# A change to a kernel

A Trainium2 kernel in raw Bass. Each change is traced through the code before it is run; then its result is given, and at the end why.

## The inputs

From the reference program:

~~~python
D_MODEL = 2048
BATCH = 1
SEQ = 256
DEPTH = 1
CHUNK = 64
Q_BLOCK = 128
MIX_WIDTH = D_MODEL
EPS = 1e-6
MLA_HEADS = 8
MLA_Q_LORA = 512
MLA_KV_LORA = 256
MLA_NOPE = 128
MLA_ROPE = 64
MLA_V = 128
ROPE_BASE = 10000.0
SB_HEADS = 8
SB_DIM = 64
FOX_HEADS = 8
FOX_DIM = 64
IN_SIZES = (MLA_Q_LORA, MLA_KV_LORA, MLA_ROPE, 3 * SB_HEADS * SB_DIM, 3 * FOX_HEADS * FOX_DIM, FOX_HEADS)
IN_WIDTH = MLA_Q_LORA + MLA_KV_LORA + MLA_ROPE + 3 * SB_HEADS * SB_DIM + 3 * FOX_HEADS * FOX_DIM + FOX_HEADS
OUT_SIZES = (MLA_HEADS * MLA_V, SB_HEADS * SB_DIM, FOX_HEADS * FOX_DIM)
D_FF = 4 * D_MODEL
kernel_name = 'hybrid_mla_stickbreak_fox_block'
_drawn_inputs = setup_inputs
def setup_inputs(seed: int = 0) -> dict:
    key = jax.random.key(seed)
    ks = jax.random.split(key, 20)
    n = jax.random.normal
    f32 = jnp.float32
    L, D = DEPTH, D_MODEL
    return {
        'x': n(ks[0], (BATCH, SEQ, D), f32),
        'c': n(ks[1], (BATCH, D), f32),
        'w_ada': n(ks[2], (L, D, 6 * D), f32) * (0.5 * D ** -0.5),
        'b_ada': n(ks[3], (L, 6 * D), f32) * 0.01,
        'norm_mix': 1.0 + 0.02 * n(ks[4], (L, D), f32),
        'w_in': n(ks[5], (L, D, IN_WIDTH), f32) * D ** -0.5,
        'q_norm': 1.0 + 0.02 * n(ks[6], (L, MLA_Q_LORA), f32),
        'w_uq': n(ks[7], (L, MLA_Q_LORA, MLA_HEADS * (MLA_NOPE + MLA_ROPE)), f32) * MLA_Q_LORA ** -0.5,
        'kv_norm': 1.0 + 0.02 * n(ks[8], (L, MLA_KV_LORA), f32),
        'w_ukv': n(ks[9], (L, MLA_KV_LORA, MLA_HEADS * (MLA_NOPE + MLA_V)), f32) * MLA_KV_LORA ** -0.5,
        'b_forget': 0.1 * n(ks[10], (L, FOX_HEADS), f32),
        'out_norm': 1.0 + 0.02 * n(ks[11], (L, MIX_WIDTH), f32),
        'w_out': n(ks[12], (L, MIX_WIDTH, D), f32) * MIX_WIDTH ** -0.5,
        'norm_ffn': 1.0 + 0.02 * n(ks[13], (L, D), f32),
        'w_ff1': n(ks[14], (L, D, D_FF), f32) * D ** -0.5,
        'w_ff2': n(ks[15], (L, D_FF, D), f32) * D_FF ** -0.5,
        'final_norm': 1.0 + 0.02 * n(ks[16], (D,), f32),
    }
def setup_inputs(seed=0):
    import zlib
    import numpy as np
    out = dict(_drawn_inputs(seed))
    spreads = {}
    factors = {'b_ada': 2.997,
     'norm_mix': 8.0,
     'q_norm': 8.0,
     'kv_norm': 8.0,
     'b_forget': 8.0,
     'out_norm': 21.845,
     'norm_ffn': 16.76,
     'final_norm': 24.563}
    for name, (base, spread) in spreads.items():
        noise = np.random.default_rng([zlib.crc32(name.encode()), seed]).standard_normal(out[name].shape)
        drawn = base * np.exp(spread * noise) if base else spread * noise
        out[name] = __import__('jax').numpy.asarray(drawn.astype(out[name].dtype))
    for name, factor in factors.items():
        out[name] = (out[name] * factor).astype(out[name].dtype)
    return out
~~~

## The kernel

This version passes the check below. Parts that the changes do not touch are left out, as marked.

~~~python
from contextlib import ExitStack
import numpy as np
import concourse.bass as bass
from concourse import mybir
P = 128
D, S, FF = 2048, 256, 8192
EPS = 1e-6
KT = D // P
H, QL, KVL, NOPE, ROPE, VD = 8, 512, 256, 128, 64, 128
DH = 64
CHUNK, ROPE_BASE = 64, 10000.0
MASKED = -1e30
BW = 512
UK = 2
UC = UK * BW
RING = 4
# ... lines 17 to 19 left out
U_UQ, U_UKV = 3 * (QL // P // UK), 4 * (KVL // P // UK)
U_LAT = U_UQ + U_UKV
LAT_ENDS = [1, 3, 5, 6, 7, 8, 9]
U_OUT = (D // BW) * (KT // UK)
HALF = FF // 2 // P
U_FF1 = (FF // 2 // BW) * (KT // UK)
U_FF2 = (D // BW) * (HALF // UK)
# ... lines 27 to 29 left out
UNITS = B_FF + 2 * (U_FF1 + U_FF2)
ADA = 4
SH_A, SC_A, G_A, SH_M, SC_M, G_M = range(6)
PARTS = (1, 1, 2, 2, 2)
PART_AT = (0, 1, 2, 4, 6, 8)
# ... lines 35 to 38 left out
def ada_of(a):
    if A_GA <= a < A_GM:
        m, half = (a - A_GA, 1) if a < A_X else (a - A_X, 0) if a < A_OUT else (a - A_X - 24, 1)
        return (G_A, SH_M, SC_M)[m // KT], m % KT, half
    pair, side, half = a // 4, a % 2, a % 4 // 2
    if a < A_GA:
        return (SC_A, SH_A)[side], pair, half
    return G_M, pair % 8 * 2 + side, half
# ... lines 47 to 53 left out
USE_FF1A, USE_FF2A, USE_FF1B, USE_FF2B, USE_END = 47, 55, 59, 67, 71
READY_XS, READY_ROT, READY_FFN, READY_END = 1, 2, 3, 4
R_MIX, R_CQ, R_CKV, R_O, R_FFN = 0, 8, 10, 11, 19
C_C, C_B, C_MIX, C_FFN, C_OUT, C_FIN, C_QN, C_KVN, C_BF, C_ONE, C_ID = np.cumsum(
    [0, D // P, 6 * KT, KT, KT, KT, KT, QL // P, KVL // P, 1, P]).tolist()
C_END = C_ID + P
K_ROT, K_COS, K_SIN, K_TRI, K_NEG, K_SEL, K_BF = np.cumsum([0, P, S, S, P, P, H]).tolist()
K_END = K_BF + 4 * P // 2
# ... lines 62 to 64 left out
AT_SB, AT_FX, AT_ML = 0, H, 2 * H
LAT_OF = ((0, 1), (2, 3), (4, 5), (6,), (7,), (8,), (9,))
# ... lines 67 to 80 left out
def hybrid_block(nc, xt_in, cols_in, consts_in, w_ada, weights, out):
    ctx = ExitStack()
    with ctx:
        def sb(name, shape, dt=F32, at=ctx):
            return at.enter_context(nc.sbuf_tensor(name, shape, dt))
        def sem(name):
            return ctx.enter_context(nc.semaphore(name))
        raw = sb("raw", [P, RING, UK, BW])
        w_hi = sb("w_hi", [P, RING, UK, BW], F32R)
        w_lo = sb("w_lo", [P, RING, UK, BW], F32R)
        xT = sb("xT", [P, KT, S])
        ada = sb("ada", [P, ADA, D // 2])
        c_rep = sb("c_rep", [P, D])
        tmp = sb("tmp", [P, 4, S])
        tmp2 = sb("tmp2", [P, 4, S])
        cols = sb("cols", [P, C_END])
        mod = sb("mod", [P, 6, KT])
        c_act = sb("c_act", [P, KT])
# ... lines 99 to 105 stand in the diff
        hss = sb("hss", [P, 2, HEADS])
        hy = sb("hy", [P, 2, HEADS])
        ht = sb("ht", [P, 2, HEADS])
        mx = sb("mx", [P, SOFT, 2])
        with ExitStack() as r:
            q_nope = sb("q_nope", [P, H, S], F32, r)
            k_nope = sb("k_nope", [P, H, S], F32, r)
            q_rope = sb("q_rope", [P, H // 2, S], F32, r)
            foxA = sb("foxA", [P, S], F32, r)
            foxG = sb("foxG", [P, S], F32, r)
# ... lines 116 to 122 stand in the diff
                qk = sb("qk", [P, 16, S], F32, v)
# ... lines 124 to 130 stand in the diff
            with ExitStack() as v:
                lat = sb("lat", [P, 6, 2, S], F32R, v)
            with ExitStack() as v:
                free = sb("free", [P, 3 * 1024], F32, v)
                pt = sb("pt", [P, 2, 3 * P], F32, v)
                el = sb("el", [P, 2, 3 * P], F32, v)
                sp = sb("sp", [P, 2, 3 * P], F32, v)
        act = sb("act", [P, HALF, 2, S], F32R)
        ssq = sb("ssq", [P, 4, S])
        sq = sb("sq", [P, 4, S])
        squares = (tmp, tmp2, sq, ssq)
        rope_raw = tmp
# ... lines 143 to 146 left out
        packed = consts[:, K_BF:K_END].bitcast(BF16)
# ... lines 148 to 150 left out
        probs = [scratch(tmp)[:, i * 384:i * 384 + 384] for i in range(2)]
        ps = [ctx.enter_context(nc.psum_tensor(f"ps{i}", [P, 4, 512], F32)) for i in range(2)]
        ld_cols, ld_const, ld_out = sem("ld_cols"), sem("ld_const"), sem("ld_out")
        ld_x = [sem(f"ld_x{i}") for i in range(4)]
        raw_full = [sem(f"raw_full{i}") for i in range(RING)]
        ada_full = [sem(f"ada_full{i}") for i in range(ADA)]
        hi_done = sem("hi_done")
        lo_pool, lo_vec = sem("lo_pool"), sem("lo_vec")
        unit_used = sem("unit_used")
        psum_ready = sem("psum_ready")
        psum_free = sem("psum_free")
# ... lines 162 to 165 left out
        t_done = sem("t_done")
        lat_summed = sem("lat_summed")
        one_added = sem("one_added")
        gain_ready = sem("gain_ready")
        zeroed = sem("zeroed")
        x_new = sem("x_new")
        sq_done = sem("sq_done")
        ssq_done = sem("ssq_done")
# ... lines 174 to 180 stand in the diff
        forget_step = sem("forget_step")
        neg_f_ready = sem("neg_f_ready")
        fox_filled = sem("fox_filled")
        fox_b_ready = sem("fox_b_ready")
        q_scaled = sem("q_scaled")
        kr_term, kr_turned, rope_turned, latent_read = sem("kr_term"), sem("kr_turned"), sem("rope_turned"), sem("latent_read")
        newton = sem("newton")
        ln_step = sem("ln_step")
# ... lines 189 to 200 left out
        def split(use):
            if USE_OUT <= use < USE_FFN:
                return (ps[0][:, 2:4, :], ps[1][:, 0:2, :])[(use - USE_OUT) % 2]
            return ps[use % 2][:, 0:2, :]
        def quarters(banks):
            return banks.rearrange("p b (h t) -> p (b h) t", h=2)
        def set_of(use):
            return quarters(split(use))
        latents = ps[0][:, 0:2, :]
        def in_use(p, b):
            return USE_IN + 8 * p + b + (1 if USE_IN + 8 * p + b >= USE_LST else 0)
        def lo_ready(u):
            return (lo_pool, u + 1) if u < B_FF else (lo_vec, u - B_FF + 1)
        crep_ps = [ps[h][:, 2:4, :].rearrange("p b n -> p (b n)") for h in range(2)]
# ... lines 215 to 221 left out
        def part_psum(b, use):
            return split(use) if b in V_BLOCKS else set_of(use)
        def ada_in_part(p, b):
            if p + 1 == len(PARTS):
                return range(A_GA + 3 * b, A_GA + 3 * b + 3)
            first, n = 8 * PART_AT[p + 1], 8 * PARTS[p + 1]
            over = 7 if PARTS[p] == 1 else 6
            return range(first + min(n, -(-n * b // over)), first + min(n, -(-n * (b + 1) // over)))
        def scaled(n):
            return n - 16 if n >= R_FFN else n - 8
        def z_bank(i):
            return ps[1][:, i % 3, :]
        def score_bank(j):
            return (ps[1][:, 0, :], ps[1][:, 1, :], ps[0][:, 0, :])[j % 3]
        def out_group(j):
            return j // 4 if j < H else 2 + (j - H) // 2
        def group_bank(g):
            return ps[1][:, 2 + g % 2, :]
        def soft_place(j):
            return AT_FX + j
        def late_bank(pair):
            return ps[0][:, 1, :] if pair < 4 else ps[0][:, pair % 2, :]
        @block.sync
        def _(sp):
            def load_unit(u):
                slot = u % RING
                if u >= RING:
                    sp.wait_ge(*lo_ready(u - RING))
                sp.dma_start(raw[:, slot, :, :].rearrange("p k n -> p (k n)"),
                             weights[u, :, :]).then_inc(raw_full[slot], 16)
            def load_ada(a):
                slot = a % ADA
                if a >= ADA:
                    sp.wait_ge(ada_done, a - ADA + 1)
                sp.dma_start(ada[:, slot, :], w_ada[a, :, :]).then_inc(ada_full[slot], 16)
            sp.dma_start(cols[:, :], cols_in).then_inc(ld_cols, 16)
            load_ada(0)
            for b in range(4):
                sp.dma_start(xT[:, 4 * b:4 * b + 4, :].rearrange("p k t -> p (k t)"),
                             xt_in[:, 4 * b * S:(4 * b + 4) * S]).then_inc(ld_x[b], 16)
            for a in range(1, ADA):
                load_ada(a)
            load_unit(0)
            for a in range(ADA, 8):
                load_ada(a)
            for u in range(1, RING):
                load_unit(u)
# ... lines 269 to 275 stand in the diff
                    for _ in range(n):
                        load_unit(u)
                        u += 1
            ahead = A_X
            for t in range(STEPS):
                while ahead < ada_at(t).stop + ADA:
                    load_ada(ahead)
                    ahead += 1
                for v in LAT_OF[t - 1] if 1 <= t < H else (-4, -3, -2, -1) if t == 0 else ():
# ... lines 285 to 294 left out
            for j in range(4):
                sp.wait_ge(result_ready, 4 * j + 4)
                src = (tmp, tmp2, sq, ssq)[j]
                sp.dma_start(out[:, 4 * j * S:(4 * j + 4) * S], scratch(src)).then_inc(ld_out, 16)
            sp.wait_ge(ld_out, 64)
        @block.scalar
        def _(sc):
            def hi(u0, step, it, j):
                slot = (u0 + j) % RING
                sc.wait_ge(raw_full[slot], 16 * ((u0 + j) // RING + 1) + (16 * step // RING) * it)
                if u0 + j >= RING:
                    sc.wait_ge(unit_used, u0 + j - RING + 1 + step * it)
                sc.activation(w_hi[:, slot, :, :], raw[:, slot, :, :], ACT.Copy).then_inc(hi_done, 1)
            def square(blocks, it, blk, added):
                sc.wait_ge(x_new, 4 * blocks + 8 * it)
                if added:
                    sc.wait_ge(ssq_done, added)
                sc.activation(sq[:, :, :], xT[:, blk:blk + 4, :], ACT.Square).then_inc(sq_done, 1)
            def square_tiles(blocks, added):
                sc.wait_ge(ssq_done, added)
                for n in range(4):
                    sc.wait_ge(x_new, 4 * blocks - 3 + n)
                    sc.activation(sq[:, n, :], xT[:, KT - 4 + n, :], ACT.Square).then_inc(sq_done, 1)
# ... lines 318 to 322 left out
            def mix_operand(j):
                sc.wait_ge(gain_ready, j + 1)
                sc.wait_ge(*((xn_first, 1) if j < 2 else (xn_rest, j // 2)))
                if j >= 2:
                    sc.wait_ge(op_lo, j - 1)
                else:
                    sc.wait_ge(psum_ready, READY_XS)
                for k in range(2):
                    ins = sc.activation(tmp[:, 2 * (j % 2) + k, :], xn[:, 2 * j + k, :], ACT.Identity,
                                        bias=mod[:, SH_A, 2 * j + k:2 * j + k + 1],
                                        scale=gain[:, 2 * j + k:2 * j + k + 1])
                ins.then_inc(t_done, 1)
                sc.wait_ge(t_done, j + 1)
                sc.activation(hT[:, 2 * j:2 * j + 2, 0, :], tmp[:, 2 * (j % 2):2 * (j % 2) + 2, :],
                              ACT.Copy).then_inc(op_hi, 1)
            def operand_hi(n, dst, bias):
                sc.wait_ge(t_ready, scaled(n) + 1)
                t = tmp[:, 2 * (n % 2):2 * (n % 2) + 2, :]
                if bias is None:
                    sc.activation(dst[:, :, 0, :], t, ACT.Copy).then_inc(op_hi, 1)
# ... lines 343 to 347 left out
            sc.activation(c_act[:, :], cols[:, C_C:C_C + KT], ACT.Exp, scale=-1.0).then_inc(silu_step, 1)
            for b in range(4):
                sc.wait_ge(ld_x[b], 16)
                sc.activation(squares[b][:, :, :], xT[:, 4 * b:4 * b + 4, :], ACT.Square).then_inc(sq_done, 1)
            hi(0, 0, 0, 0)
            rough(1)
            for u in range(1, RING):
# ... lines 355 to 357 left out
            for p, n in enumerate(PARTS):
                for b in range(BLOCKS):
# ... lines 360 to 364 left out
                    elif b == 3:
                        sc.wait_ge(part_done, 8 * p + 2)
                        sc.activation(sq[:, :, :], pT[:, T_CQ:T_CQ + 4, :], ACT.Square).then_inc(sq_done, 1)
                        sc.activation(tmp2[:, 0:2, :], pT[:, T_CKV:T_CKV + 2, :], ACT.Square).then_inc(sq_done, 1)
# ... lines 369 to 372 left out
                    if p + 1 == len(PARTS) and b == 4:
# ... lines 374 to 380 left out
                        sc.activation(qk[:, 0:4, :], qk[:, 0:4, :], ACT.Copy, scale=DH ** -0.5).then_inc(q_scaled, 1)
                    if p + 1 == len(PARTS) and b == 7:
                        sc.wait_ge(part_done, 8 * p + 6)
                        sc.activation(qk[:, 8:12, :], qk[:, 8:12, :], ACT.Copy, scale=DH ** -0.5).then_inc(q_scaled, 1)
# ... lines 385 to 387 left out
                    if p == 0:
                        sc.wait_ge(unit_used, b + 1)
                        sc.activation(part_dest(b), part_psum(b, in_use(0, b)), ACT.Copy).then_inc(part_done, 1)
                        sc.wait_ge(part_done, b + 1)
                        sc.sem_inc(psum_free, 1)
            operand_hi(R_CQ + 2, lat[:, 4:6, :, :], None)
            sc.wait_ge(forget_step, 6)
            sc.activation(foxG[32:32 + H, :], foxA[0:H, :], ACT.Copy, scale=-1.0).then_inc(neg_f_ready, 1)
            dests = [q_nope[:, 0:4, :], q_nope[:, 4:8, :], rope_raw[:, :, :], k_nope[:, 0:4, :],
                     k_nope[:, 4:8, :], v_mla[:, :, 0:BW], v_mla[:, :, BW:2 * BW]]
            def read_latent(n):
                sc.wait_ge(unit_used, B_LAT + LAT_OF[n][-1] + 1)
# ... lines 400 to 428 left out
            def copy_pt(j):
                sc.wait_ge(probs_turned, j + 1)
                sc.wait_ge(out_ready, H - 1 + j)
                sc.activation(pt[:, j % 2, :], score_bank(j)[:, 0:3 * P], ACT.Copy).then_inc(probs_copied, 1)
            def square_outputs(n):
# ... lines 434 to 439 left out
                sc.activation(scratch(tmp2).rearrange("p (q c) -> p q c", q=2), o_tok[:, :, c:c + BW],
# ... lines 441 to 446 left out
            def out_hi(pair):
                sc.wait_ge(out_turned, pair + 1)
                for k in range(2):
                    kt = (2 * pair + k + 8) % KT
                    dst = oT[:, kt - 8, 0, :] if pair < 4 else hT[:, kt, 0, :]
                    ins = sc.activation(dst, late_bank(pair)[:, k * S:(k + 1) * S], ACT.Copy,
                                        scale=cols[:, C_OUT + kt:C_OUT + kt + 1])
                ins.then_inc(op_hi, 1)
# ... lines 455 to 490 left out
            sc.activation(crep_ps[1], c_rep[:, D // 2:D], ACT.Copy).then_inc(c_back, 1)
# ... lines 492 to 500 left out
                if j in (13, 17, 25):
                    b = (13, 17, 25).index(j)
                    square(b + 1, 0, 4 * b, b)
            square_tiles(4, 3)
            rough(3)
            for j in range(8):
                if j == 0:
                    sc.wait_ge(ada_done, A_GM)
                operand_hi(R_FFN + j, hT[:, 2 * j:2 * j + 2, :, :], mod[:, SH_M, 2 * j:2 * j + 2])
            for half in range(2):
                base = B_FF + half * (U_FF1 + U_FF2)
                use1 = (USE_FF1A, USE_FF1B)[half]
                for it in range(4):
                    for b in range(2):
# ... lines 515 to 522 stand in the diff
                def down(it, last=False):
                    for b in range(2):
                        for j in range(16):
                            if not (last and b == 1 and j >= 16 - LAG):
                                hi(base + U_FF1 + LAG, 32, it, 16 * b + j)
                        if last and b == 1:
                            square_tiles(12, 6)
                        elif half == 1:
                            square(8 + b + 1, it, 4 * b + 8 * it, 3 + b + 2 * it)
                if half == 0:
                    for it in range(2):
                        down(it)
                else:
                    down(0)
                    down(1, last=True)
            rough(4)
        @block.gpsimd
        def _(gp):
            def add_squares(n):
                gp.wait_ge(sq_done, n)
                gp.tensor_tensor(ssq[:, :, :], ssq[:, :, :], sq[:, :, :], ALU.add).then_inc(ssq_done, 1)
            def lo(u):
                slot = u % RING
                gp.wait_ge(hi_done, u + 1)
                gp.tensor_tensor(w_lo[:, slot, :, :], raw[:, slot, :, :],
                                 w_hi[:, slot, :, :].bitcast(F32), ALU.subtract).then_inc(lo_pool, 1)
            for u in range(U_IN):
                lo(u)
                if u in (3, 11, 15):
                    b = (3, 11, 15).index(u) + 1
                    gp.wait_ge(rstd_ready, 1)
                    gp.tensor_tensor(xn[:, 4 * b:4 * b + 4, :], xT[:, 4 * b:4 * b + 4, :],
                                     rstd[:, 0, :].unsqueeze(1).to_broadcast([P, 4, S]),
                                     ALU.mult).then_inc(xn_rest, 1)
# ... lines 557 to 564 left out
            def fox_operand(n):
                if n >= 2:
                    gp.wait_ge(scores_done, H + n - 1)
                gp.tensor_scalar(foxB[:, n % 2, :], foxG[:, :], consts[:, K_SEL + n:K_SEL + n + 1], None,
                                 ALU.mult).then_inc(fox_b_ready, 1)
            cos4 = consts[:, K_COS:K_COS + S].unsqueeze(1).to_broadcast([P, 4, S])
# ... lines 571 to 578 left out
            gp.tensor_tensor(q_rope[:, :, :], rope_raw[:, :, :], cos4, ALU.mult).then_inc(rope_term, 1)
# ... lines 580 to 583 left out
            gp.tensor_tensor(q_rope[:, :, :], q_rope[:, :, :], tmp2[:, :, :], ALU.add).then_inc(rope_done, 1)
            for n in range(2, H):
                fox_operand(n)
            for n, at in enumerate((AT_SB, AT_FX)):
                gp.wait_ge(head_scaled, n + 1)
                for q in range(2):
                    o = o_tok[:, q, H * VD + n * BW:H * VD + (n + 1) * BW].rearrange("p (h d) -> p h d", d=DH)
                    gp.tensor_tensor(o, o, hss[:, q, at:at + H].unsqueeze(2).to_broadcast([P, H, DH]),
                                     ALU.mult).then_inc(normed, 1)
# ... lines 593 to 605 left out
        def _(ve):
            def lo(u):
                slot = u % RING
                ve.wait_ge(hi_done, u + 1)
                ve.tensor_tensor(w_lo[:, slot, :, :], raw[:, slot, :, :],
                                 w_hi[:, slot, :, :].bitcast(F32), ALU.subtract).then_inc(lo_vec, 1)
            def ada_tile(a):
                slot = a % ADA
# ... lines 614 to 623 left out
                ve.wait_ge(ada_full[slot], 16 * (a // ADA + 1))
# ... lines 625 to 633 left out
            def invert(n, halves=1):
                y, t, r = y0[:, 0:halves, :], tmp2[:, 0:halves, :], rstd[:, 0:halves, :]
                ve.wait_ge(root_done, n)
                ve.scalar_tensor_tensor(out=t, in0=y, scalar=-0.5, in1=y, op0=ALU.mult,
                                        op1=ALU.mult).then_inc(newton, 1)
                ve.wait_ge(newton, 2 * n - 1)
                ve.tensor_tensor(t, t, r, ALU.mult).then_inc(newton, 1)
                ve.wait_ge(newton, 2 * n)
                ve.scalar_tensor_tensor(out=r, in0=t, scalar=1.5, in1=y, op0=ALU.add,
                                        op1=ALU.mult).then_inc(rstd_ready, 1)
                ve.wait_ge(rstd_ready, n)
            def make_gain(g, c, k0, n, last):
                ve.wait_ge(ada_done, last + 1)
                ve.tensor_tensor(gain[:, k0:k0 + n], mod[:, g, k0:k0 + n], cols[:, c + k0:c + k0 + n],
                                 ALU.mult).then_inc(gain_ready, 1)
            def slot_of(n):
                return tmp[:, 2 * (n % 2):2 * (n % 2) + 2, :]
            def scaled_pair(n, src, g, half):
                if n >= 2:
                    ve.wait_ge(op_lo, n - 1)
                for k in range(2):
                    ins = ve.scalar_tensor_tensor(out=slot_of(n)[:, k, :], in0=src[:, k, :], scalar=g[:, k:k + 1],
                                                  in1=rstd[:, half, :], op0=ALU.mult, op1=ALU.mult)
                ins.then_inc(t_ready, 1)
            def operand_lo(n, dst, bias):
                ve.wait_ge(op_hi, n + 1)
                if bias is None:
                    ve.tensor_tensor(dst[:, :, 1, :], slot_of(n), dst[:, :, 0, :].bitcast(F32),
                                     ALU.subtract).then_inc(op_lo, 1)
                else:
                    for k in range(2):
                        ins = ve.scalar_tensor_tensor(out=dst[:, k, 1, :], in0=slot_of(n)[:, k, :],
                                                      scalar=bias[:, k:k + 1], in1=dst[:, k, 0, :].bitcast(F32),
                                                      op0=ALU.add, op1=ALU.subtract)
                    ins.then_inc(op_lo, 1)
# ... lines 669 to 672 left out
            def add_block(p, b):
                use, dst = in_use(p, b), part_dest(b)
                if p == 1 and b == 0:
                    ve.wait_ge(psum_free, USE_IN + 9)
                ve.wait_ge(part_done, 8 if p == 1 else 8 * (p - 1) + b + 1)
                ve.wait_ge(unit_used, 8 * PART_AT[p] + PARTS[p] * (b + 1))
                ve.tensor_tensor(dst, dst, part_psum(b, use), ALU.add).then_inc(part_done, 1)
                ve.wait_ge(part_done, 8 * p + b + 1)
                ve.sem_inc(psum_free, 1)
            def gate_block(use, used, step, blocks, blk, g, it):
                ve.wait_ge(unit_used, used + step * it)
                for n in range(4):
                    x = xT[:, blk + n, :]
                    ins = ve.scalar_tensor_tensor(out=x, in0=set_of(use)[:, n, :], scalar=mod[:, g, blk + n:blk + n + 1],
                                                  in1=x, op0=ALU.mult, op1=ALU.add).then_inc(x_new, 1)
                ve.wait_ge(x_new, 4 * blocks + 4 + 8 * it)
                ve.sem_inc(psum_free, 1)
            ve.sem_inc(psum_free, 1)
            ve.wait_ge(ld_cols, 16)
            for n, g in enumerate((SC_A, SC_M)):
                ve.tensor_scalar(plus_one[:, n * KT:(n + 1) * KT], cols[:, C_B + KT * g:C_B + KT * g + KT], 1.0, None,
                                 ALU.add).then_inc(one_added, 1)
            ve.wait_ge(silu_step, 1)
            den = small[:, 0:KT]
            ve.tensor_scalar(den, c_act[:, :], 1.0, None, ALU.add).then_inc(silu_step, 1)
# ... lines 698 to 700 left out
            ve.tensor_tensor(c_act[:, :], cols[:, C_C:C_C + KT], den, ALU.mult).then_inc(silu_step, 1)
            ve.wait_ge(one_added, 2)
            def mix_gain(j):
                ve.wait_ge(ada_done, 8 * j + 8)
                for k in range(2 * j, 2 * j + 2):
                    ins = ve.tensor_scalar(gain[:, k:k + 1], mod[:, SC_A, k:k + 1],
                                           cols[:, C_MIX + k:C_MIX + k + 1], None, ALU.mult)
                ins.then_inc(gain_ready, 1)
            def mix_lo(j):
                ve.wait_ge(op_hi, j + 1)
                ve.tensor_tensor(hT[:, 2 * j:2 * j + 2, 1, :], tmp[:, 2 * (j % 2):2 * (j % 2) + 2, :],
                                 hT[:, 2 * j:2 * j + 2, 0, :].bitcast(F32), ALU.subtract).then_inc(op_lo, 1)
            def latent_means():
# ... lines 714 to 716 left out
                for k, n_feat in enumerate((QL, KVL)):
                    ins = ve.tensor_scalar(rstd[:, k, :], banks[:, 0, k * S:(k + 1) * S], 1.0 / n_feat, EPS,
                                           ALU.mult, ALU.add)
                ins.then_inc(mean_done, 1)
                ve.wait_ge(ld_const, 16)
                ve.tensor_tensor(sp[:, 0, 0:S], pT[:, T_KR, :], consts[:, K_COS:K_COS + S], ALU.mult).then_inc(kr_term, 1)
                ve.wait_ge(kr_turned, 1)
                ve.tensor_tensor(sp[:, 1, 0:S], banks[:, 1, 0:S], consts[:, K_SIN:K_SIN + S],
                                 ALU.mult).then_inc(kr_term, 1)
                ve.wait_ge(kr_term, 2)
                ve.sem_inc(psum_free, 1)
                ve.tensor_tensor(pT[:, T_KR, :], sp[:, 0, 0:S], sp[:, 1, 0:S], ALU.add).then_inc(rope_done, 1)
# ... lines 729 to 736 left out
            ve.sem_inc(psum_free, 1)
            ada_tile(3)
            invert(1)
            ve.tensor_tensor(xn[:, 0:4, :], xT[:, 0:4, :], rstd[:, 0, :].unsqueeze(1).to_broadcast([P, 4, S]),
                             ALU.mult).then_inc(xn_first, 1)
# ... lines 742 to 745 left out
            for p, n in enumerate(PARTS):
                last = p + 1 == len(PARTS)
                for b in range(BLOCKS):
# ... lines 749 to 764 left out
                    if last and b == 3:
                        ve.tensor_scalar(fx, pT[0:H, T_F, :], cols[0:H, C_BF:C_BF + 1], None,
                                         ALU.add).then_inc(forget_step, 1)
# ... lines 768 to 783 left out
            ve.tensor_tensor_scan(foxA[0:H, :], cols[0:H, C_ONE:C_ONE + 1].to_broadcast([H, S]), fx, 0.0,
                                  ALU.mult, ALU.add).then_inc(forget_step, 1)
            sin4 = consts[:, K_SIN:K_SIN + S].unsqueeze(1).to_broadcast([P, 4, S])
            def softplus(i):
# ... lines 788 to 790 left out
                ve.scalar_tensor_tensor(out=sp[:, i % 2, :], in0=z_bank(i)[:, 0:3 * P], scalar=0.0,
                                        in1=el[:, i % 2, :], op0=ALU.max, op1=ALU.add).then_inc(softplus_done, 1)
# ... lines 793 to 797 left out
            def read_group(n):
                ready, src, c, heads = ((4, ps[1][:, 3, :], H * VD, 4), (8, ps[1][:, 3, :], H * VD + 4 * DH, 4),
# ... lines 800 to 803 left out
                ve.wait_ge(out_ready, ready)
# ... lines 805 to 807 left out
            def sum_outputs(n):
                at, heads = ((AT_SB, 8), (AT_FX, 8), (AT_ML, 4), (AT_ML + 4, 4))[n]
                ve.wait_ge(out_squared, n + 1)
                ve.tensor_reduce(hss[:, :, at:at + heads],
                                 scratch(tmp2).rearrange("p (q h d) -> p q h d", q=2, h=heads), AX.X,
                                 ALU.add).then_inc(out_summed, 1)
            def head_mean(n, at, count, feats):
                h, r, t = hss[:, :, at:at + count], row[:, :, at:at + count], ht[:, :, at:at + count]
                ve.scalar_tensor_tensor(out=t, in0=r, scalar=EPS, in1=r, op0=ALU.mult,
                                        op1=ALU.mult).then_inc(head_step, 1)
                ve.wait_ge(head_step, n)
                return ve.scalar_tensor_tensor(out=h, in0=h, scalar=1.0 / feats, in1=t, op0=ALU.mult, op1=ALU.add)
            def head_newton(n, at, count):
                h, y, t = hss[:, :, at:at + count], hy[:, :, at:at + count], ht[:, :, at:at + count]
                ve.wait_ge(head_ln, (n // 4) * 2 + 2)
                ve.scalar_tensor_tensor(out=t, in0=y, scalar=-0.5, in1=y, op0=ALU.mult,
                                        op1=ALU.mult).then_inc(head_step, 1)
                ve.wait_ge(head_step, n + 1)
                ve.tensor_tensor(t, t, h, ALU.mult).then_inc(head_step, 1)
                ve.wait_ge(head_step, n + 2)
                ve.scalar_tensor_tensor(out=h, in0=t, scalar=1.5, in1=y, op0=ALU.add,
                                        op1=ALU.mult).then_inc(head_scaled, 1)
            def out_lo(pair):
                ve.wait_ge(op_hi, R_O + pair + 1)
                for k in range(2):
                    kt = (2 * pair + k + 8) % KT
                    dst = oT[:, kt - 8, :, :] if pair < 4 else hT[:, kt, :, :]
                    ins = ve.scalar_tensor_tensor(
                        out=dst[:, 1, :], in0=late_bank(pair)[:, k * S:(k + 1) * S],
                        scalar=cols[:, C_OUT + kt:C_OUT + kt + 1], in1=dst[:, 0, :].bitcast(F32),
                        op0=ALU.mult, op1=ALU.subtract)
                ins.then_inc(op_lo, 1)
            for t in range(STEPS):
# ... lines 841 to 847 left out
                if t == H:
                    ve.wait_ge(psum_ready, READY_ROT)
                    ve.tensor_tensor(tmp2[:, :, :], quarters(latents), sin4, ALU.mult).then_inc(rope_turned, 1)
# ... lines 851 to 854 left out
                if t == H + 4:
# ... lines 856 to 858 left out
                    ve.tensor_scalar(h, h, 1.0 / DH, EPS, ALU.mult, ALU.add).then_inc(head_step, 1)
# ... lines 860 to 883 left out
            for n in range(H):
                for q in range(2):
                    o = o_tok[:, q, n * VD:(n + 1) * VD]
                    ins = ve.tensor_scalar(o, o, hss[:, q, AT_ML + n:AT_ML + n + 1], None, ALU.mult)
                if n % 2 == 1:
                    ins.then_inc(normed_mla, 1)
# ... lines 890 to 892 left out
            def gate_out(b):
                gate_block(USE_OUT + b, B_OUT + OUT_ENDS[b], 0, b, 4 * b, G_A, 0)
# ... lines 895 to 902 left out
            make_gain(SC_M, C_FFN, 0, KT, A_GM - 1)
            ve.wait_ge(gain_ready, 9)
            ve.wait_ge(psum_ready, READY_FFN)
            mean(USE_FFN, 1, 0, D).then_inc(mean_done, 1)
            ve.wait_ge(mean_done, 3)
            ve.sem_inc(psum_free, 1)
            invert(3)
            for j in range(9):
                if j < 8:
# ... lines 912 to 917 stand in the diff
                for it in range(8):
                    for j in range(8):
                        lo(base + LAG + 8 * it + j)
                        if half == 0 and j == 1 and it == 0:
                            ve.wait_ge(c_kept, 2)
# ... lines 923 to 936 stand in the diff
                use2 = (USE_FF2A, USE_FF2B)[half]
                if half == 0:
                    ve.wait_ge(ada_done, A_END)
                def down(it, last=False):
                    for b in range(2):
# ... lines 942 to 949 stand in the diff
                else:
                    down(0)
                    down(1, last=True)
            ve.wait_ge(psum_ready, READY_END)
            mean(USE_END, 0, 0, D).then_inc(mean_done, 1)
            invert(4)
            for k in range(KT):
                dst = (tmp, tmp2, sq, ssq)[k // 4]
                ve.scalar_tensor_tensor(out=dst[:, k % 4, :], in0=xT[:, k, :], scalar=cols[:, C_FIN + k:C_FIN + k + 1],
                                        in1=rstd[:, 0, :], op0=ALU.mult, op1=ALU.mult).then_inc(result_ready, 1)
        @block.tensor
        def _(pe):
            def take(use):
                if use >= 1:
                    pe.wait_ge(psum_free, use)
            def unit(u, banks, rhs, kt0, ready, first, last):
                slot = u % RING
                acc = quarters(banks)
                pe.wait_ge(*ready)
                pe.wait_ge(hi_done, u + 1)
                for k in range(UK):
                    for n in range(4):
                        w = w_hi[:, slot, k, n * P:(n + 1) * P]
                        for half in range(2):
                            pe.matmul(acc[:, n, :], w, rhs[:, kt0 + k, half, :],
                                      start=first and k == 0 and n % 2 == 0 and half == 0, stop=False,
                                      skip_group_check=True)
                pe.wait_ge(*lo_ready(u))
                for k in range(UK):
                    for n in range(4):
# ... lines 980 to 985 stand in the diff
                pe.wait_ge(hi_done, u + 1)
                for k in range(UK):
                    for t in range(2):
                        for half in range(2):
                            pe.matmul(acc[:, t, :], lhs[:, kt0 + k, half, t * P:(t + 1) * P], w_hi[:, slot, k, :],
                                      start=first and k == 0 and half == 0, stop=False, skip_group_check=True)
                pe.wait_ge(*lo_ready(u))
                for k in range(UK):
                    for t in range(2):
                        ins = pe.matmul(acc[:, t, :], lhs[:, kt0 + k, 0, t * P:(t + 1) * P], w_lo[:, slot, k, :],
                                        start=False, stop=last and k == UK - 1, skip_group_check=True)
                ins.then_inc(unit_used, 1)
            def product(u0, units, use, rhs, kt0, ready, turned=False):
                take(use)
                for j in range(units):
                    (turned_unit if turned else unit)(u0 + j, split(use), rhs, kt0 + UK * j, ready(j), j == 0,
                                                      j == units - 1)
            def residual_sums(use, bank, added, squares):
                s = ps[use % 2][:, bank, 0:S]
# ... lines 1005 to 1007 left out
                for k in range(4):
                    pe.wait_ge(sq_done, squares + k + 1)
                    ins = pe.matmul(s, ones, sq[:, k, :], start=False, stop=(k == 3))
                ins.then_inc(psum_ready, 1)
            pe.wait_ge(ld_cols, 16)
            pe.wait_ge(silu_step, 4)
            for h in range(2):
                for k in range(8):
                    ins = pe.matmul(crep_ps[h][:, k * P:(k + 1) * P],
                                    c_act[:, 8 * h + k:8 * h + k + 1].to_broadcast([P, P]), ident,
                                    start=True, stop=True)
                ins.then_inc(c_spread, 1)
            for k in range(KT):
                if k % 4 == 0:
                    pe.wait_ge(sq_done, k // 4 + 1)
                ins = pe.matmul(ps[0][:, 0, 0:S], ones, squares[k // 4][:, k % 4, :], start=(k == 0), stop=(k == KT - 1))
            ins.then_inc(psum_ready, 1)
            for p, n in enumerate(PARTS):
                for b in range(BLOCKS):
                    product(8 * PART_AT[p] + n * b, n, in_use(p, b), hT, 2 * PART_AT[p],
                            lambda j: (op_lo, PART_AT[p] + j + 1), turned=b in V_BLOCKS)
                    if p + 1 == len(PARTS) and b == 3:
                        take(USE_LST)
                        banks = split(USE_LST)
                        pe.wait_ge(sq_done, 5)
                        for k in range(4):
                            ins = pe.matmul(banks[:, 0, 0:S], ones, sq[:, k, :], start=(k == 0), stop=False,
                                            skip_group_check=True)
                        ins.then_inc(lat_summed, 1)
                        pe.wait_ge(sq_done, 6)
                        for k in range(2):
                            ins = pe.matmul(banks[:, 0, S:2 * S], ones, tmp2[:, k, :], start=False, stop=(k == 1),
                                            skip_group_check=True)
                        ins.then_inc(lat_summed, 1)
                        pe.wait_ge(ld_const, 16)
                        pe.matmul(banks[:, 1, 0:S], consts[:, K_ROT:K_ROT + P], pT[:, T_KR, :], start=True,
                                  stop=True).then_inc(kr_turned, 1)
            def latent(n):
                if n:
                    pe.wait_ge(latent_read, n)
                else:
                    pe.wait_ge(psum_free, USE_OUT)
                units = LAT_OF[n]
                for j, v in enumerate(units):
                    (turned_unit if n >= 5 else unit)(B_LAT + v, latents, lat, (0 if n < 3 else 4) + UK * j,
                                                      (op_lo, R_CQ + j + 1 if n < 3 else R_CKV + 1),
                                                      j == 0, j == len(units) - 1)
            def rotate_queries():
                pe.wait_ge(latent_read, 7)
                for b in range(2):
                    ins = pe.matmul(latents[:, b, :], consts[:, K_ROT:K_ROT + P],
                                    rope_raw[:, 2 * b:2 * b + 2, :], start=True, stop=True)
                ins.then_inc(psum_ready, 1)
            def stick_scores(i):
# ... lines 1062 to 1065 left out
                if i == 0:
                    pe.wait_ge(q_scaled, 1)
                    pe.wait_ge(psum_free, USE_OUT + 1)
# ... lines 1069 to 1073 left out
                pe.matmul(z[:, S:S + P], ident16, mask_sb, start=False, stop=True,
                          skip_group_check=True).then_inc(scores_done, 1)
            def stick_sums(i):
# ... lines 1077 to 1081 left out
                pe.matmul(z[:, S:S + P], triangle, e[:, S:S + P], start=False, stop=True,
                          skip_group_check=True).then_inc(sums_done, 1)
# ... lines 1084 to 1094 left out
            def soft_scores(j):
# ... lines 1096 to 1112 left out
                for q in range(2):
                    for m, (lhs, rhs) in enumerate(terms):
                        pe.matmul(s[:, q * P:(2 * q + 1) * P], lhs[:, q * P:(q + 1) * P], rhs[:, 0:(q + 1) * P],
                                  start=q == 0 and m == 0, stop=False, skip_group_check=True)
                    ins = pe.matmul(s[:, 2 * q * P:(2 * q + 1) * P], ident16, mask, start=False, stop=q == 1,
                                    skip_group_check=True)
                ins.then_inc(scores_done, 1)
            def turn(j):
                pe.wait_ge(probs_ready, j + 1)
                for b in range(3):
                    ins = pe.transpose(score_bank(j)[:, b * P:(b + 1) * P], probs[j % 2][:, b * P:(b + 1) * P], ident)
                ins.then_inc(probs_turned, 1)
            def soft_weigh(j):
                g, n, d = out_group(j), j % H, DH if j < H else VD
                v = v_fx if j < H else v_mla
                first = j % (4 if j < H else 2) == 0
                at = 0 if first else j % (4 if j < H else 2) * 2 * d
                pe.wait_ge(probs_copied, j + 1)
                if first:
# ... lines 1132 to 1134 left out
            def out_turn(pair):
                if pair < 4:
                    pe.wait_ge(normed, 2 * (pair // 2) + 2)
                    if pair:
                        pe.wait_ge(op_lo, R_O + pair)
                else:
                    pe.wait_ge(normed_mla, pair - 3)
                    pe.wait_ge(op_lo, R_O + pair - 1)
                for k in range(2):
                    kt = (2 * pair + k + 8) % KT
                    for q in range(2):
                        c = k * S + q * P
                        ins = pe.transpose(late_bank(pair)[:, c:c + P], o_tok[:, q, kt * P:(kt + 1) * P], ident)
                ins.then_inc(out_turned, 1)
            def out_unit(j):
                b, k = OUT_BLOCK[j], OUT_K[j]
                if k == 0:
                    take(USE_OUT + b)
# ... lines 1153 to 1156 left out
                unit(B_OUT + j, split(USE_OUT + b), oT if k < 4 else hT, 2 * (k % 4), (op_lo, R_O + k + 1),
# ... lines 1158 to 1183 left out
            for j in range(2, U_OUT):
                if j in (7, 8):
                    out_turn(2 * j - 10)
                    out_turn(2 * j - 9)
                out_unit(j)
            take(USE_FFN)
            residual_sums(USE_FFN, 1, 3, 9)
            for half in range(2):
# ... lines 1192 to 1200 stand in the diff
    return np.asarray(v).reshape(-1, P).T
def shape_constants():
    c = np.zeros((P, K_END), np.float32)
    m = np.arange(P)
    low = m % ROPE < ROPE // 2
    c[m[low] + ROPE // 2, K_ROT + m[low]] = -1.0
    c[m[~low] - ROPE // 2, K_ROT + m[~low]] = 1.0
    inv = np.float32(ROPE_BASE) ** (-np.arange(0, ROPE, 2, dtype=np.float32) / np.float32(ROPE))
# ... lines 1209 to 1217 left out
    c[:, K_BF:K_END] = np.ascontiguousarray(halves).view(np.float32)
# ... lines 1219 to 1221 left out
def units_of(w):
    k, n = w.shape
    return w.reshape(k // (UK * P), UK, P, n // BW, BW).transpose(3, 0, 2, 1, 4).reshape(-1, P, UC)
def kernel(x, c, w_ada, b_ada, norm_mix, w_in, q_norm, w_uq, kv_norm, w_ukv, b_forget,
# ... lines 1226 to 1237 left out
    parts = [w_in[UK * P * at:UK * P * (at + n)] for at, n in zip(PART_AT, PARTS)]
# ... lines 1239 to 1247 left out
    ada = a(w_ada)[0].T.reshape(6, KT, P, D)
# ... lines 1249 to 1258 left out
    xt = a(x)[0].reshape(S, KT, P).transpose(2, 1, 0).reshape(P, -1)
    arrays = {"xt": xt, "cols": cols, "consts": shape_constants(), "ada": ada, "weights": weights}
# ... lines 1261 to 1263 left out
    y = nc.dram_tensor("y", (P, KT * S), F32, kind="ExternalOutput").ap()
# ... lines 1265 to 1267 left out
    return np.ascontiguousarray(got.reshape(P, KT, S).transpose(2, 1, 0).reshape(1, S, D))
~~~

## The check

Each version is built for the chip and then run in the instruction-level simulator with its race detector on. The run must end, and the outputs must be finite and agree with the reference within bounds. A version can fail by a data race, a semaphore race, a deadlock, NaN or inf, wrong values, a read of memory that it has not written, or a refusal by the build. The simulator fills memory that was never written with NaN and refuses most reads of bytes that still belong to an earlier tile.

## Change 1, to the kernel above

~~~diff
--- before.py
+++ after.py
@@ -99,7 +99,7 @@
         gain = sb("gain", [P, KT])
         plus_one = sb("plus_one", [P, 2 * KT])
         half_sum = sb("half_sum", [P, 2])
-        part_sum = sb("part_sum", [P, 6 * KT - 8])
+        part_sum = sb("part_sum", [P, 6 * KT])
         rstd = sb("rstd", [P, 2, S])
         small = sb("small", [P, KT])
         row = sb("row", [P, 2, HEADS])
@@ -116,7 +116,6 @@
             foxB = sb("foxB", [P, 2, S], F32, r)
             v_mla = sb("v_mla", [P, 2, H * VD], F32, r)
         hT = sb("hT", [P, KT, 2, S], F32R)
-        sb("apart", [P, 32])
         with ExitStack() as r:
             pT = sb("pT", [P, 8, S], F32, r)
             with ExitStack() as v:
@@ -124,7 +123,7 @@
             oT = sb("oT", [P, 8, 2, S], F32R, r)
             v_sb = sb("v_sb", [P, 2, BW], F32, r)
             v_fx = sb("v_fx", [P, 2, BW], F32, r)
-            consts = sb("consts", [P, K_END + 8], F32, r)
+            consts = sb("consts", [P, K_END], F32, r)
             with ExitStack() as v:
                 xn = sb("xn", [P, KT, S], F32, v)
             o_tok = sb("o_tok", [P, 2, D], F32, r)
@@ -174,7 +173,7 @@
         mean_done, root_done, rstd_ready = sem("mean_done"), sem("root_done"), sem("rstd_ready")
         t_ready = sem("t_ready")
         op_hi, op_lo = sem("op_hi"), sem("op_lo")
-        relu_done, relu2, squared = sem("relu_done"), sem("relu2"), sem("squared")
+        half_read, summed, relu2, x_half = sem("half_read"), sem("summed"), sem("relu2"), sem("x_half")
         act_hi, act_lo = sem("act_hi"), sem("act_lo")
         part_done = sem("part_done")
         rope_term, rope_done = sem("rope_term"), sem("rope_done")
@@ -269,7 +268,7 @@
             u = RING
             for p, n in enumerate(PARTS):
                 if p + 2 == len(PARTS):
-                    sp.dma_start(consts[:, 0:K_END], consts_in).then_inc(ld_const, 16)
+                    sp.dma_start(consts[:, :], consts_in).then_inc(ld_const, 16)
                 for b in range(BLOCKS):
                     for a in ada_in_part(p, b):
                         load_ada(a)
@@ -515,8 +514,9 @@
                         for j in range(8):
                             hi(base + LAG, 16, it, 8 * b + j)
                         sc.wait_ge(unit_used, base + 8 * b + 8 + 16 * it)
-                        sc.wait_ge(squared, 8 * half + b + 2 * it)
-                        sc.activation(tmp[:, :, :], set_of(use1 + b + 2 * it), ACT.Relu).then_inc(relu_done, 1)
+                        if half or it or b:
+                            sc.wait_ge(relu2, 8 * half + b + 2 * it)
+                        sc.activation(tmp[:, :, :], ps[(use1 + b) % 2][:, :, 0:S], ACT.Copy).then_inc(half_read, 1)
                         sc.wait_ge(relu2, 8 * half + b + 1 + 2 * it)
                         sc.activation(act[:, 4 * b + 8 * it:4 * b + 8 * it + 4, 0, :], tmp2[:, :, :],
                                       ACT.Copy).then_inc(act_hi, 1)
@@ -912,6 +912,19 @@
                     norm_t(R_FFN, j)
                 if j:
                     norm_lo(R_FFN, SH_M, j - 1)
+            def gate_halves(use, used, step, blocks, blk, it):
+                ve.wait_ge(unit_used, used + step * it)
+                for n in range(4):
+                    x = xT[:, blk + n, :]
+                    ve.scalar_tensor_tensor(out=x, in0=ps[use % 2][:, n, S:2 * S], scalar=mod[:, G_M, blk + n:blk + n + 1],
+                                            in1=x, op0=ALU.mult, op1=ALU.add).then_inc(x_half, 1)
+                for n in range(4):
+                    x = xT[:, blk + n, :]
+                    ve.wait_ge(x_half, 4 * (blocks - 4) + 8 * it + n + 1)
+                    ve.scalar_tensor_tensor(out=x, in0=ps[use % 2][:, n, 0:S], scalar=mod[:, G_M, blk + n:blk + n + 1],
+                                            in1=x, op0=ALU.mult, op1=ALU.add).then_inc(x_new, 1)
+                ve.wait_ge(x_new, 4 * blocks + 4 + 8 * it)
+                ve.sem_inc(psum_free, 1)
             for half in range(2):
                 base = B_FF + half * (U_FF1 + U_FF2)
                 use1 = (USE_FF1A, USE_FF1B)[half]
@@ -923,14 +936,15 @@
                         if half == 0 and j % 2 == 1:
                             ada_tile(A_GM + 4 * it + j // 2)
                     n = 8 * half + it + 1
-                    ve.wait_ge(relu_done, n)
+                    ve.wait_ge(half_read, n)
+                    ve.tensor_tensor(tmp[:, :, :], tmp[:, :, :], ps[(use1 + it) % 2][:, :, S:2 * S],
+                                     ALU.add).then_inc(summed, 1)
+                    ve.wait_ge(summed, n)
+                    ve.sem_inc(psum_free, 1)
                     if n > 1:
                         ve.wait_ge(act_lo, n - 1)
-                    ve.scalar_tensor_tensor(out=tmp2[:, :, :], in0=set_of(use1 + it), scalar=0.0, in1=tmp[:, :, :],
+                    ve.scalar_tensor_tensor(out=tmp2[:, :, :], in0=tmp[:, :, :], scalar=0.0, in1=tmp[:, :, :],
                                             op0=ALU.max, op1=ALU.mult).then_inc(relu2, 1)
-                    ve.wait_ge(relu2, n)
-                    ve.sem_inc(psum_free, 1)
-                    ve.sem_inc(squared, 1)
                     ve.wait_ge(act_hi, n)
                     ve.tensor_tensor(act[:, 4 * it:4 * it + 4, 1, :], tmp2[:, :, :],
                                      act[:, 4 * it:4 * it + 4, 0, :].bitcast(F32), ALU.subtract).then_inc(act_lo, 1)
@@ -942,8 +956,8 @@
                         for j in range(16):
                             if not (last and b == 1 and j >= 16 - LAG):
                                 lo(base + U_FF1 + LAG + 32 * it + 16 * b + j)
-                        gate_block(use2 + b + 2 * it, base + U_FF1 + 16 * b + 16, 32, 4 + 4 * half + b,
-                                   4 * b + 8 * it, G_M, it)
+                        gate_halves(use2 + b + 2 * it, base + U_FF1 + 16 * b + 16, 32, 4 + 4 * half + b,
+                                    4 * b + 8 * it, it)
                 if half == 0:
                     for it in range(2):
                         down(it)
@@ -980,6 +994,25 @@
                         ins = pe.matmul(acc[:, n, :], w_lo[:, slot, k, n * P:(n + 1) * P], rhs[:, kt0 + k, 0, :],
                                         start=False, stop=last and k == UK - 1, skip_group_check=True)
                 ins.then_inc(unit_used, 1)
+            def wide_unit(u, acc, rhs, kt0, ready, first, last):
+                slot = u % RING
+                pe.wait_ge(*ready)
+                pe.wait_ge(hi_done, u + 1)
+                for k in range(UK):
+                    for n in range(4):
+                        pe.matmul(acc[:, n, :], w_hi[:, slot, k, n * P:(n + 1) * P],
+                                  rhs[:, kt0 + k, :, :].rearrange("p h t -> p (h t)"),
+                                  start=first and k == 0, stop=False, skip_group_check=True)
+                pe.wait_ge(*lo_ready(u))
+                for k in range(UK):
+                    for n in range(4):
+                        ins = pe.matmul(acc[:, n, 0:S], w_lo[:, slot, k, n * P:(n + 1) * P], rhs[:, kt0 + k, 0, :],
+                                        start=False, stop=last and k == UK - 1, skip_group_check=True)
+                ins.then_inc(unit_used, 1)
+            def wide_product(u0, units, use, rhs, ready):
+                take(use)
+                for j in range(units):
+                    wide_unit(u0 + j, ps[use % 2], rhs, UK * j, ready(j), j == 0, j == units - 1)
             def turned_unit(u, acc, lhs, kt0, ready, first, last):
                 slot = u % RING
                 pe.wait_ge(*ready)
@@ -1192,9 +1225,9 @@
                 base = B_FF + half * (U_FF1 + U_FF2)
                 use1, use2 = ((USE_FF1A, USE_FF2A), (USE_FF1B, USE_FF2B))[half]
                 for b in range(8):
-                    product(base + 8 * b, 8, use1 + b, hT, 0, lambda j: (op_lo, R_FFN + j + 1))
+                    wide_product(base + 8 * b, 8, use1 + b, hT, lambda j: (op_lo, R_FFN + j + 1))
                 for b in range(4):
-                    product(base + U_FF1 + 16 * b, 16, use2 + b, act, 0, lambda j: (act_lo, 8 * half + j // 2 + 1))
+                    wide_product(base + U_FF1 + 16 * b, 16, use2 + b, act, lambda j: (act_lo, 8 * half + j // 2 + 1))
             take(USE_END)
             residual_sums(USE_END, 0, 6, 16)
 def feature_columns(v):
~~~

### Trace

1. Hunks in order.
   - `part_sum` grows from 88 to 96 floats.
   - The `apart` tensor (32 floats) goes, and `consts` loses 8 columns.
   - Semaphores `relu_done` and `squared` go; `half_read`, `summed` and `x_half` come.
   - The `consts` DMA now takes the whole tensor.
   - ScalarE in FF1 copies `ps[..][:, :, 0:S]` into `tmp` in place of a Relu.
   - VectorE gains `gate_halves`, and its FF1 step adds the columns S:2S, frees PSUM and then squares.
   - The down gates call `gate_halves`.
   - TensorE gains `wide_unit` and `wide_product`, over four banks of `ps[use % 2]`, and both FFN products use them.

2. Space and aliasing. The growth is 32 bytes, against 128 + 32 removed. Does the shift make new overlaps? The first stack holds 8+8+4+1+1+2+8 = 32 KiB, and `hT` is 16·2·256·4 = 32 KiB, so `apart` separated nothing that overlapped. After it, `pT` sits at offset 0. `K_END` is 904 + 256 = 1160 floats = 4640 bytes (before: 4672). `o_tok` ends at 53792, `free` at 66080, `pt` at 69152, `el` at 72224 and `sp` at 75296. `act` ends at 65536, `ssq` at 69632 and `sq` at 73728. The nearest edge is `sp[:, 1, :]`, at 72224 + 1536 = 73760, still 32 bytes above the end of `sq`. The `el` and `sp` halves overlap the same `sq` tiles as before. The region's end falls. Closed.

3. The `consts` load. The tensor is now `[P, K_END]`, which is the width the old slice `consts[:, 0:K_END]` gave. The shapes agree.

4. Operands of `wide_unit`. `rhs[:, kt0 + k, :, :]` is `[P, 2, 256]`, flattened to 512 contiguous columns. The Trainium skill's TensorE page allows a 128×512 moving operand for all dtypes, and 512 fp32 fill one 2 KiB bank. `acc[:, n, :]` is exactly bank n. `w_hi` and `hT`/`act` are both `F32R`, and the passing `turned_unit` already streams 512 columns of `w_hi`.

5. Accumulation bits. `start=first and k == 0` fires once for each n, each in its own bank, and covers all 512 columns. The later `w_hi` matmuls add over 0:2S, and the `w_lo` matmuls add over 0:S, whose bits are set. No second start falls into an open bank. Columns 0:S hold w_hi·x_hi + w_lo·x_hi; S:2S hold w_hi·x_lo. Their sum is the old result.
   Does S:2S, which never gets `stop=True`, matter? In `soft_scores`, the q = 0 block's last matmul has `stop=q == 1`, so `s[:, 0:P]` never gets a stop either, and it feeds the scores under the same `skip_group_check`. The PSUM page of the Trainium skill says the last flag has no observable effect. Closed on both grounds.

6. Who holds the new banks? FF1A starts at use 47, on `ps[1]`, all four banks. Banks 2:4 of `ps[1]` are `crep_ps[1]`, rewritten by ScalarE at `c_back`. `take(47)` needs `psum_free` ≥ 47, which frees use 45 but does not name those banks. The unit's first wait is `(op_lo, R_FFN + 1)`. VectorE reaches that increment after `make_gain(SC_M, C_FFN, 0, KT, A_GM - 1)`, which waits `ada_done` ≥ A_GM, so every adaptive tile below A_GM has finished with `crep_ps[1]`. Use 48 takes `ps[0]`: use 46's mean has been read before its `psum_free`, use 44 on banks 2:4 is freed, and the `late_bank` readers precede `op_lo` of the FFN operand. Closed.

7. Do the adaptive tiles from A_GM on, run inside FF1A, read `c` from banks 2:4? They need both halves, since `ada_of` returns `a % 4 // 2`. `crep_ps[0]` was overwritten by the output product in `ps[0][:, 2:4, :]`, so half 0 cannot come from there without another restore. The loop has `ve.wait_ge(c_kept, 2)` just before the first such tile, and `c_rep` is `[P, D]`, wide enough for both halves. That points to SBUF for both. The line selecting the source is among the left-out lines 614 to 623. Nothing printed shows a PSUM read there, so no fault rests on it, but it stays the open risk.

8. FF1 by hand. Index 0: ScalarE waits `unit_used` base+8, copies to `tmp`, `half_read` 1. VectorE waits 1, adds `ps[1][:, :, S:2*S]` in place, `summed` 1, waits it, then increments `psum_free`; both PSUM reads are then complete. `relu2` 1 reads `tmp` and writes `tmp2`: max(t,0)·t.
   Index 1: ScalarE waits `relu2` ≥ 1 before overwriting `tmp`. VectorE waits `act_lo` ≥ 1 before overwriting `tmp2`, and `act_lo` 1 follows `act_hi` 1.
   Index 8 (half 1): `relu2` ≥ 8. Index 15: `half_read` 16, `act_lo` ≥ 15. The first copy finds `tmp` read by the last FFN operand, whose `op_lo` gates the units it waited on.

9. Removed waits. `ve.wait_ge(relu2, n)` guarded the PSUM release; the release now follows `summed`. The `act_lo` subtraction reads `tmp2` after `act_hi` n, which ScalarE issues after `relu2` n. `squared` has its role taken by `relu2`. The add and `gate_halves` have one PSUM input each, and no two engines read the set together: VectorE waits for `half_read`.

10. `gate_halves`. Half 0, b = 0, it = 0: `blocks` = 4, waits `x_half` n+1. b = 1: 4+n+1. it = 1: 8+n+1 and 12+n+1. Half 1, `blocks` = 8: 16+n+1, ending at 32; increments total 32. `x_new` starts at 16, and the first final wait is 4·4+4 = 20; the last is 4·9+4+8 = 48. `square_tiles(12, 6)` waits 45..48, after the second addition to each tile. The half 1 reread of `xT` follows the waited half 0 `x_new`. `psum_free` still rises once per use, 47 to 70, so `take(71)` matches. `residual_sums(USE_END, 0, ...)` uses `ps[1]` while use 70 drains `ps[0]`.

11. Deadlock. PE fills use u+1 on the other set, and VectorE frees u after `half_read`, which needs only units of u and the previous `relu2`. FF2 waits `act_lo` 8·half + j//2 + 1, at most 8 or 16, all produced. No cycle appears.

12. No fault is found. The riskiest new access is the write to `ps[1]` banks 2:4 at use 47, closed by the `op_lo` wait behind `ada_done` ≥ A_GM; what remains is the unseen source of the later tiles, which `c_kept` 2 suggests is `c_rep`. The forecast is a pass.

Verdict before the run: it passes the check (chance of passing: 86 in 100).

### Result

The version passed the check. It also gave the right result on a Trainium2 chip.

## Why change 1 passed

A near version deadlocked:

~~~text
DeadlockException: Deadlock detected!
simulate(): machine quiescent with 42 timeline(s) still parked — deadlock:
  core 0 I-1946: parked on SemWait { wait: SyncWait { sync_type: semaphore, id: 143, ant_name: Some("relu2"), wait_mode: sem_ge_imm, wait_value: Some(1), wait_reg: None }, receive_overhead_ns: 8 }
  core 0 I-2997: parked on SemWait { wait: SyncWait { sync_type: semaphore, id: 133, ant_name: Some("sq_done"), wait_mode: sem_ge_imm, wait_value: Some(14), wait_reg: None }, receive_overhead_ns: 35 }
[cut]
~~~

From that version to this one:

~~~diff
--- before.py
+++ after.py
@@ -509,8 +509,13 @@
             for half in range(2):
                 base = B_FF + half * (U_FF1 + U_FF2)
+                use1 = (USE_FF1A, USE_FF1B)[half]
                 for it in range(4):
                     for b in range(2):
                         for j in range(8):
                             hi(base + LAG, 16, it, 8 * b + j)
+                        sc.wait_ge(unit_used, base + 8 * b + 8 + 16 * it)
+                        if half or it or b:
+                            sc.wait_ge(relu2, 8 * half + b + 2 * it)
+                        sc.activation(tmp[:, :, :], ps[(use1 + b) % 2][:, :, 0:S], ACT.Copy).then_inc(half_read, 1)
                         sc.wait_ge(relu2, 8 * half + b + 1 + 2 * it)
                         sc.activation(act[:, 4 * b + 8 * it:4 * b + 8 * it + 4, 0, :], tmp2[:, :, :],
~~~

The rule comes from the code: every `wait_ge` for 1 or more needs an increment that can run before it. The FF1 hand-over is a ring of three semaphores. ScalarE copies `ps[(use1 + b) % 2][:, :, 0:S]` into `tmp` and raises `half_read`. VectorE does `ve.wait_ge(half_read, n)`, adds the S:2S columns, raises `summed`, frees PSUM and raises `relu2`. ScalarE then waits for `relu2` at 8 * half + b + 1 + 2 * it before it writes `act`.

The line that keeps this alive is `sc.activation(tmp[:, :, :], ps[(use1 + b) % 2][:, :, 0:S], ACT.Copy).then_inc(half_read, 1)`. It is the only printed increment of `half_read`. The wait in front of it is skipped at index 0 by `if half or it or b:`, and at index i asks only for `relu2` i.

The near version lacks this copy, its two waits and `use1`. Its message shows I-1946 parked on `relu2` at 1, the value of ScalarE's first wait before the `act` write. VectorE is likely parked on `half_read` at 1, which the cut message does not print. I-2997, waiting for `sq_done` 14, is likely downstream: 14 is half 1's first square, which ScalarE never reaches.

The values hold too: each bank gets one start, both column halves are added, and the activation is max(t, 0)·t.

The trace in hindsight. The forecast was right. Step 8 decided it: it runs the copy, `half_read`, `summed` and `relu2` by hand at index 0 and finds each wait fed. Step 11 carries this to the absence of a cycle. Recounted: `o_tok` ends at 53792, `sp[:, 1, :]` starts at 73760 against 73728 for the end of `sq`, `x_half` ends at 32 and `x_new` at 48. Step 7 rested on left-out lines about where the later adaptive tiles read `c`; the result settles that they come out right as run. The chip run also settles that S:2S without a `stop=True` gives right values there.

To carry over. When an engine hand-over is rebuilt around new semaphores, find for each new wait the increment that feeds it, and run the first trip to see that the increment does not itself wait on what follows it.
